# A change to a kernel

A Trainium2 kernel in Tile. Each change is traced through the code before it is run; then its result is given, and at the end why.

## The inputs

From the reference program:

~~~python
D_MODEL = 1024
BATCH = 1
SEQ = 512
DEPTH = 2
HEAD_DIM = 64
DSW_GROUPS = ((128, 1), (512, 4), (2048, 16))
DSW_HEADS_PER_GROUP = 4
DSW_HEADS = DSW_HEADS_PER_GROUP * len(DSW_GROUPS)
SB_HEADS = D_MODEL // (4 * HEAD_DIM)
W_A = DSW_HEADS * HEAD_DIM
W_B = SB_HEADS * HEAD_DIM
OUT_A = DSW_HEADS_PER_GROUP * HEAD_DIM
OUT_B = W_B
N_IN = 3 * W_A + 3 * W_B + 2 * D_MODEL
BLOCK = 128
D_FF = 2816
CONV_WIDTH = 3
RMS_EPS = 1e-6
N_MEM = 256
EPS = 1e-6
SC_WIDTH = D_MODEL // 2
SC_GROUPS = 8
CONV_K = 3
POOL_WIDTH = D_MODEL // 2
POOL_WINDOWS = (2, 4, 8, 16)
POOL_GROUP = POOL_WIDTH // len(POOL_WINDOWS)
EVEN_IN = 3 * SC_WIDTH + POOL_WIDTH
EVEN_MIX = SC_WIDTH + POOL_WIDTH
ML_HEADS = 4
ML_HEAD_DIM = 128
ML_WIDTH = ML_HEADS * ML_HEAD_DIM
ML_CHUNK = 64
MLA_HEADS = 8
QK_NOPE = 64
QK_ROPE = 32
V_DIM = 64
Q_LORA = 384
KV_LORA = 256
MLA_WIDTH = MLA_HEADS * V_DIM
Q_BLOCK = 128
ROPE_THETA = 10000.0
ODD_SPLIT = tuple(int(v) for v in np.cumsum(ODD_SIZES)[:-1])
def setup_inputs(seed=0):
    out = dict(first_inputs(seed))
    for name, value in second_inputs(seed + 1).items():
        if name != "x":
            out[name + "_2"] = value
    return out
def setup_inputs(seed=0):
    import zlib
    import numpy as np
    out = dict(_drawn_inputs(seed))
    spreads = {}
    factors = {'b_gate': 8.0,
     'conv_b': 4.266,
     'norm_xattn_g_2': 8.0,
     'mem_norm_g_2': 5.883,
     'od_q_norm_g_2': 8.0,
     'od_kv_norm_g_2': 8.0,
     'od_ml_norm_g_2': 3.228}
    for name, (base, spread) in spreads.items():
        noise = np.random.default_rng([zlib.crc32(name.encode()), seed]).standard_normal(out[name].shape)
        drawn = base * np.exp(spread * noise) if base else spread * noise
        out[name] = __import__('jax').numpy.asarray(drawn.astype(out[name].dtype))
    for name, factor in factors.items():
        out[name] = (out[name] * factor).astype(out[name].dtype)
    return out
~~~

## The kernel

This version passes the check below. Parts that the changes do not touch are left out, as marked.

~~~python
import concourse.bass as bass
import concourse.tile as tile
from concourse import mybir
F32 = mybir.dt.float32
F32R = mybir.dt.float32r
I32 = mybir.dt.int32
AF = mybir.ActivationFunctionType
ALU = mybir.AluOpType
AX = mybir.AxisListType
MUL, ADD, SUB, MAX = ALU.mult, ALU.add, ALU.subtract, ALU.max
P = 128
S = 512
# ... lines 13 to 29 left out
def dsl(start, n, step=1):
    return bass.ds(start, n, step=step)
class Ctx:
# ... lines 33 to 35 left out
        self.pc = pool("const")
# ... lines 37 to 43 left out
        self.later = []
# ... lines 45 to 47 left out
    def t(self, name="t", dt=F32, shape=(P, S)):
        return self.pg.tile(list(shape), dt, tag="t", bufs=self.NT, name=self.nm(name))
    def ps(self, shape=(P, S)):
        return self.pps.tile(list(shape), F32, tag="ps", bufs=8, name=self.nm("ps"))
    def small(self, name, shape, dt=F32, bufs=4):
        n = 1
        for s in shape[1:]:
            n *= s
        tag = f"s{n}"
        return self.pg.tile(list(shape), dt, tag=tag, bufs=8, name=self.nm(name))
# ... lines 58 to 60 left out
        self.raw, self.hl, self.todo = {}, {}, []
        self.nsplit = 0
    def _load(self):
        i = self.loaded
        c = self.chunks[i]
        t = self.pw.tile([P, 2048], F32, tag="raw", bufs=3, name=self.nm("raw"))
# ... lines 67 to 70 left out
        self.raw[i] = v
        self.loaded += 1
    def _start_split(self):
# ... lines 74 to 78 left out
        if c["own"]:
            hi, lo = (Parts([self.t(s, F32R) for _ in range(c["kc"] // 2)]) for s in ("hi", "lo"))
        else:
            hi, lo = (self.pw.tile([P, 2048], F32R, tag=s, bufs=2, name=self.nm(s))[:, 0:n].rearrange("p (k c) -> p k c", k=c["kc"])
                      for s in ("hi", "lo"))
        self.hl[i] = (hi, lo)
        nc, raw = self.nc, self.raw[i]
        g = lambda t, v: v(t) if callable(v) else t[v]
        def cp(d, s):
            def f():
                nc.scalar.activation(g(hi, d), g(raw, s), AF.Copy)
                nc.vector.tensor_tensor(g(lo, d), g(raw, s), g(hi, d).bitcast(F32), op=SUB)
            return f
        if c["split"] is None:
# ... lines 93 to 95 left out
        else:
            if c["zero"]:
                nc.gpsimd.memset(hi[c["zero"]].bitcast(F32), 0.0)
                nc.gpsimd.memset(lo[c["zero"]].bitcast(F32), 0.0)
            self.todo = [cp(d, s) for d, s in c["split"]]
        self.nsplit += 1
    def pump(self, npieces=None):
        if npieces is None:
# ... lines 104 to 110 left out
    def _pieces(self, npieces):
        while npieces > 0:
# ... lines 113 to 116 left out
            self.todo.pop(0)()
            npieces -= 1
            if not self.todo:
                self.raw.pop(self.nsplit - 1)
    ahead = 1
    ticks = 2
    def next(self, name, ticks=2):
        i = self.cur
        assert self.chunks[i]["name"] == name, (self.chunks[i]["name"], name)
        self.hl.pop(i - 2, None)
# ... lines 127 to 131 left out
        return self.hl.pop(i)
# ... lines 133 to 135 left out
    def step(self):
        for g in list(self.bgs):
            if g not in self.bgs:
                continue
# ... lines 140 to 155 left out
    def tick(self, *evacs):
        self.pump()
        later, self.later = self.later, []
        for e in evacs:
            self.evac(e)
        for f in later:
# ... lines 162 to 164 left out
    def settle(self):
        later, self.later = self.later, []
        for f in later:
# ... lines 168 to 178 left out
    def split(self, src, name, scale=None):
        nc = self.nc
        h = self.t(name + "h", F32R)
        l = self.t(name + "l", F32R)
        n = src.shape[-1]
        hv, lv = h[:, 0:n], l[:, 0:n]
        if scale is None:
            nc.scalar.activation(hv, src, AF.Copy)
            nc.vector.tensor_tensor(lv, src, hv.bitcast(F32), op=SUB)
        else:
            nc.scalar.activation(hv, src, AF.Copy, scale=scale)
            nc.vector.scalar_tensor_tensor(lv, src, scale, hv.bitcast(F32), op0=MUL, op1=SUB)
        return hv, lv
class Parts:
    def __init__(self, tiles):
        self.tiles = [t.rearrange("p (k c) -> p k c", k=2) for t in tiles]
    def __getitem__(self, at):
        p, k, c = at
        if isinstance(k, slice):
            return self.tiles[k.start // 2][p, :, c]
        return self.tiles[k // 2][p, k % 2, c]
def slice_k(a, b):
    return (slice(None), slice(a, b), slice(None))
def chunk(name, dma, kc, rc, oc=None, split=None, zero=None):
    return dict(name=name, dma=dma, kc=kc, rc=rc, oc=oc or rc, split=split, zero=zero, own=False)
# ... lines 204 to 206 left out
def make_plan(a):
# ... lines 208 to 226 left out
    for l in range(2):
# ... lines 228 to 239 left out
        else:
# ... lines 241 to 245 left out
            pl.append(chunk("cg", [(sl(0, 128), wv[:, :, 2312:2440]), (sl(128, 8), wv[:, :, 2048:2056]), (sl(136, 32), wv[:, :, 2696:2728])],
                            8, 168, oc=256, zero=sl(128, 128),
                            split=[((al, slice(k, k + 4), slice(0, 128)),) * 2 for k in (0, 4)]
# ... lines 249 to 252 left out
            ukv["split"] = [(lambda t, k=k, s=s: t[:, k, 512 * s:512 * s + 512].rearrange("p (h c) -> p h c", h=8),
# ... lines 254 to 256 left out
            for i in range(2):
                src = a["od_w_uq_2"][0][:, 384 * i:384 * i + 384].rearrange("(k p) c -> p k c", p=P)
                sp = [(lambda t, d0=d0, n=n: t.rearrange("p k (h c) -> p k h c", h=4)[:, :, :, d0:d0 + n],
                       lambda t, s0=s0, n=n: t.rearrange("p k (h c) -> p k h c", h=4)[:, :, :, s0:s0 + n])
                      for d0, s0, n in ((0, 0, 96), (96, 80, 16), (112, 64, 16))]
                pl.append(chunk("uq", [(slice_k(0, 3), src)], 3, 384, oc=512, split=sp))
# ... lines 263 to 277 left out
def ffn_plan(wu, wd):
    pl = []
    for f0, f1 in FPARTS:
        for f in range(f0, f1, 2):
            pl.append(wchunk("fa", wu, 0, 8, 128 * f))
            pl.append(wchunk("fv", wu, 0, 8, 2816 + 128 * f))
        for i in range(4):
            pl.append(wchunk("fd", wd, 128 * f0, f1 - f0, 256 * i))
    return pl
class Kern(Ctx):
    NT = 44
    def setup(self):
        nc, a, pc = self.nc, self.a, self.pc
        self.x = [pc.tile([P, S], F32, tag=f"x{j}", name=f"x{j}") for j in range(KT)]
        self.cst = pc.tile([P, NCST], F32, tag="cst", name="cst")
        self.prm = pc.tile([P, NPRM], F32, tag="prm", name="prm")
        nc.scalar.dma_start(self.prm[:, 0:16], a["prm"][:, 0:16])
        first = self.chunks[0]["dma"]
        raw = self.pw.tile([P, 2048], F32, tag="raw", bufs=3, name="raw0").rearrange("p (k c) -> p k c", k=KT)
        self.raw[0] = raw
        self.loaded = 1
# ... lines 299 to 304 left out
        self.tri = self.cst[:, C_TRI:C_TRI + 128]
        self.caus = self.cst[:, C_CAUS:C_CAUS + 128]
        self.ones = pc.tile([P, P], F32, tag="ones", name="ones")
        nc.vector.memset(self.ones, 1.0)
        self.nones = pc.tile([P, P], F32, tag="nones", name="nones")
        nc.vector.memset(self.nones, -1.0)
        w = pc.tile([P, 4], F32, tag="warm", name="warm")
        nc.scalar.activation(w, self.ones[:, 0:4], AF.Copy)
    def setup2(self):
# ... lines 314 to 319 stand in the diff
        nc.gpsimd.tensor_tensor(self.gfm, self.pcol("norm_f", 0, 8), self.pcol("norm_mix_g_2", 0, 8), op=MUL)
    def pcol(self, name, i, n=1):
        c = PCOL[name] + i
        return self.prm[:, c:c + n]
    def norm_begin(self, gain, gain2=None):
        self.norm_ready = False
        self.ngain, self.ngain2 = gain, gain2
        self.xh, self.xl = [None] * KT, [None] * KT
        self.sqs = [[], []]
    def sumsq(self, src, slot, scale=None, apart=False, to=0, dve=False):
        nc = self.nc
        n = src.shape[-1]
        acc = self.sqs[slot]
        q = self.t("sq")[:, 0:n]
        if scale is None:
# ... lines 335 to 337 left out
        if not acc or apart:
            acc.append(q)
        else:
            (nc.vector if dve else nc.gpsimd).tensor_tensor(acc[to], acc[to], q, op=ADD)
    def norm_tile(self, j):
        g = self.ngain(j)
        self.xh[j], self.xl[j] = self.split(self.x[j], "x", scale=g)
        dve = j == KT - 1
        self.sumsq(self.x[j], 0, dve=dve)
        if self.ngain2 is not None:
            self.sumsq(self.x[j], 1, scale=self.ngain2(j), dve=dve)
    def rsqrt(self, v, n, out=None):
        nc = self.nc
        t = self.small("ri", [P, n], I32, bufs=6)
        nc.vector.tensor_single_scalar(t, v.bitcast(I32), 1, op=ALU.logical_shift_right)
        y = self.small("ry", [P, n], bufs=6)
        nc.vector.tensor_scalar(y.bitcast(I32), t, -1.0, float(0x5f3759df), op0=MUL, op1=ADD)
        q = self.small("rq", [P, n], bufs=6)
        out = y if out is None else out
# ... lines 357 to 361 left out
    def colsum(self, sq, nt, perm, dim):
# ... lines 363 to 365 left out
        tk = [slice(T * P, (T + 1) * P) for T in range(nt)] + ([dsl(j, P, 4) for j in range(nt)] if perm else [])
        for i, t in enumerate(tk):
            for b, q in enumerate(sq):
                nc.tensor.matmul(ps[:, i:i + 1], lhsT=q[:, t], rhs=self.ones[:, 0:1], start=(b == 0), stop=(b == len(sq) - 1))
        v = self.small("v", [P, n], bufs=6)
        nc.vector.tensor_scalar(v, ps[:, 0:n], 1.0 / dim, EPS, op0=MUL, op1=ADD)
        return v
    def rows(self, r, nt):
        ps = self.ps()
        for T in range(nt):
            self.nc.tensor.matmul(ps[:, T * P:(T + 1) * P], lhsT=r[:, T:T + 1].to_broadcast([P, P]), rhs=self.ident, start=True, stop=True)
        return ps[:, 0:nt * P]
    def norm_gen(self, perm=False, rows=True):
        nc = self.nc
        v = self.colsum(self.sqs[0], 4, perm, D)
        n = v.shape[-1]
        two = self.ngain2 is not None
        u = self.colsum(self.sqs[1], 4, False, D) if two else None
        rcol = self.pc.tile([P, 8], F32, tag="rcol", bufs=2, name=self.nm("rcol"))
        r = self.rsqrt(v, n, None if two else rcol[:, 0:n])
        yield
        if two:
            psf = self.rows(r, 4)
            self.Rf = self.t("Rf")
            nc.scalar.copy(self.Rf, psf)
            r2 = self.small("r2", [P, 4], bufs=6)
# ... lines 392 to 398 left out
        if rows:
            ps = self.rows(rcol, 4)
            self.Rb = self.pc.tile([P, S], F32, tag="Rb", bufs=2, name=self.nm("Rb"))
            nc.scalar.copy(self.Rb, ps)
        self.norm_ready = True
    def unit(self, ps, hl, nt, ks, first=True, last=True, xs=None, k0=0):
        hi, lo = hl
        xh, xl = xs or (self.xh, self.xl)
        for k in ks:
            self.mm3(ps, hi[:, k, nt * P:(nt + 1) * P], lo[:, k, nt * P:(nt + 1) * P], xh[k0 + k], xl[k0 + k],
                     first and k == ks[0], last and k == ks[-1])
    def unit_tok(self, ps, hl, toks, xs=None, rhs=None):
        hi, lo = hl
        xh, xl = xs or (self.xh, self.xl)
        n = len(xh)
        for k in range(n):
            r = (slice(None), k, slice(None)) if rhs is None else None
            rh, rl = (hi[r], lo[r]) if rhs is None else rhs(k)
            self.mm3(ps, xh[k][:, toks], xl[k][:, toks], rh, rl, k == 0, k == n - 1)
    def late_pair(self, hl, early, late, xs=None, mid=None):
# ... lines 419 to 422 left out
        if mid is not None:
            self.bg(mid)
            next(mid)
        for i, k in enumerate(late):
# ... lines 427 to 442 left out
    def mixer1(self, l):
        nc = self.nc
        va = [self.pv.tile([P, 4, 2, 3, 64], F32, tag="va", bufs=3, name=self.nm("va")) for _ in range(3)]
        for g in range(3):
            nc.gpsimd.memset(va[g][:, :, :, 1], 1.0)
        vb = self.pv.tile([P, 4, 256], F32, tag="vb", bufs=1, name=self.nm("vb"))
        qT, kT = {}, {}
        def ev_q(dst, key, scale, perm):
            def f(nt, ps):
                t = self.t("q")
                dst[(key, nt)] = t
# ... lines 454 to 458 left out
                if scale is None:
# ... lines 460 to 463 left out
        def v_chunk(name, dst, perm):
            hl = self.next(name, 4)
            for j in range(4):
                p = self.ps()
                self.unit_tok(p[:, 0:256], hl, dsl(j, P, 4) if perm else slice(j * P, (j + 1) * P))
                def ev(p=p, j=j):
                    o, i = dst[:, j], p[:, 0:256]
                    if dst is not vb:
                        o, i = o[:, :, dsl(0, 2, 2)], i.rearrange("p (a b c) -> p a b c", a=2, b=2)
                    c = 4 + j if perm else j
                    nc.scalar.activation(o, i, AF.Copy, scale=self.rcol[:, c:c + 1])
# ... lines 475 to 478 left out
            self.tick(lambda: ev(0, p[0]), lambda: ev(1, p[1]))
            self.first_pair(self.next("kb"), ev_q(kT, "b", None, False), self.norm_gen(perm=True))
        else:
            self.first_pair(self.next("qb"), ev_q(qT, "b", 0.125, False), self.norm_gen(perm=True))
            self.pair("kb", ev_q(kT, "b", None, False))
        v_chunk("vb", vb, False)
        assert self.norm_ready and not self.pending
        oB = []
        gB = self.bg(self.mixer_b(qT, kT, vb, oB))
        st = dict(S={}, m={})
        gS = []
        for g in range(3):
            self.pair(f"q{g}", ev_q(qT, g, 0.125, g > 0))
            self.pair(f"k{g}", ev_q(kT, g, None, g > 0))
            gS.append(self.bg(self.mixer_a_scores(g, qT, kT, st)))
        v_chunk("v0", va[0], False)
        for g in gS:
            self.finish(g)
        gE = self.bg(self.mixer_a_exp(st))
# ... lines 498 to 501 left out
        gA = self.bg(self.mixer_a(va, st, oA))
        ga, gb = [], []
        def ev_g(dst):
            def f(nt, ps):
                t = self.t("g")
                c = 16 * l + (8 if dst is gb else 0) + len(dst)
                dst.append(t)
                nc.vector.tensor_tensor(t, ps, self.Rb, op=MUL)
                nc.scalar.activation(t, t, AF.Tanh, scale=0.5, bias=self.hbias[:, c:c + 1])
# ... lines 511 to 518 left out
        for i in range(4):
            hl = self.next("br")
            for nt in range(2):
# ... lines 522 to 525 left out
                def ev(pa=pa, pb=pb, j=j):
# ... lines 527 to 529 left out
                    def sp():
                        h, lo = self.split(ga[j], "m", scale=0.5)
                        mh.append(h)
                        ml.append(lo)
                    self.later.append(sp)
# ... lines 535 to 538 left out
    def mixer_b(self, qT, kT, vb, oB):
# ... lines 540 to 542 left out
        for hp in range(2):
            po = None
            for hh in range(2):
# ... lines 546 to 548 left out
                z = [self.ps() for _ in range(3)]
                sp = [self.t("sp") for _ in range(3)]
                wid = (512, 512, 256)
                for kt in (0, 1, 3, 2):
                    b, o, n = seg[kt]
                    nc.tensor.matmul(z[b][:, o:o + n], lhsT=k[rs, kt * P:(kt + 1) * P], rhs=q[rs, kt * P:S],
                                     start=(kt != 3), stop=False, skip_group_check=True)
                for b in range(3):
                    nc.scalar.activation(sp[b][:, 0:wid[b]], z[b][:, 0:wid[b]], AF.Abs)
                for b in range(3):
                    nc.scalar.activation(sp[b][:, 0:wid[b]], sp[b][:, 0:wid[b]], AF.Exp, scale=-1.0)
                for b in range(3):
                    nc.scalar.activation(sp[b][:, 0:wid[b]], sp[b][:, 0:wid[b]], AF.Ln, bias=1.0)
                yield
                for b in range(3):
                    nc.vector.scalar_tensor_tensor(sp[b][:, 0:wid[b]], z[b][:, 0:wid[b]], 0.0, sp[b][:, 0:wid[b]], op0=MAX, op1=ADD)
                sg = {kt: sp[b][:, o:o + n] for kt, (b, o, n) in seg.items()}
                for kt in range(4):
                    d = sg[kt][:, 0:P]
                    nc.gpsimd.affine_select(out=d, in_=d, pattern=[[1, P]], compare_op=ALU.is_gt, fill=0.0, base=0, channel_multiplier=-1)
                acc = [self.t("acc"), self.t("acc")]
                a2, a1 = acc[0][:, 0:256], acc[1][:, 0:384]
                nc.gpsimd.tensor_copy(a2[:, 0:P], sg[2][:, 0:P])
                nc.gpsimd.tensor_tensor(a2[:, P:256], sg[2][:, P:256], sg[3], op=ADD)
# ... lines 573 to 592 stand in the diff
                for kt in range(4):
                    nc.tensor.matmul(po[rs, kt * P:S], lhsT=vb[:, kt, h * 64:(h + 1) * 64], rhs=ag[kt], start=(kt == 0), stop=(kt == 3))
                if hh == 1:
                    oB.append(self.split(po, "oB"))
    def mixer_a_scores(self, g, qT, kT, st):
        nc = self.nc
        m = self.small("m", [P, 4, 4, 2], bufs=3)
        st["m"][g] = m
        jobs = [((0, 1), 0), ((2, 3), 0)]
        if g == 0:
            jobs += [((1, 2), 1), ((3,), 1)]
            nc.gpsimd.memset(m[:, 0, :, 1], NEG)
        for Ts, prev in jobs:
            n = len(Ts)
            w = n * 256
            for par in range(2):
                ps = self.ps()
                rs = slice(64 * par, 64 * par + 64)
                for i, T in enumerate(Ts):
                    for hp in range(2):
                        c = (2 * i + hp) * P
                        nc.tensor.matmul(ps[:, c:c + P], lhsT=qT[(g, hp)][rs, T * P:(T + 1) * P],
                                         rhs=kT[(g, hp)][rs, (T - prev) * P:(T - prev + 1) * P], start=True, stop=True)
                s = self.t("S")
                for i, T in enumerate(Ts):
                    for hp in range(2):
                        st["S"][(g, T, prev, 2 * hp + par)] = s[:, (2 * i + hp) * P:(2 * i + hp + 1) * P]
                bias = self.bias[:, (g + 1 if g else prev), 256 * par:256 * par + 256]
                for i in range(n):
                    nc.vector.tensor_tensor(s[:, 256 * i:256 * i + 256], ps[:, 256 * i:256 * i + 256], bias, op=ADD)
                nc.vector.tensor_reduce(m[:, Ts[0]:Ts[0] + n, dsl(par, 2, 2), prev],
                                        s[:, 0:w].rearrange("p (t h k) -> p t h k", t=n, h=2), axis=AX.X, op=MAX)
            yield
    def mixer_a_exp(self, st):
        nc = self.nc
        m = st["m"]
        m0 = self.small("m0", [P, 4, 4])
        mp = self.small("mp", [P, 4, 4])
        nc.vector.tensor_tensor(m0, m[0][:, :, :, 0], m[0][:, :, :, 1], op=MAX)
        for T in range(4):
            nc.gpsimd.dma_start(mp[32 * T:32 * T + 32, :, :], m0[:, T, :])
        mq = self.small("mq", [P, 4, 4])
        nc.vector.tensor_tensor(mq, m[1][:, :, :, 0], m[2][:, :, :, 0], op=MAX)
        yield
        yield
        nc.vector.tensor_tensor(mq, mq, mp, op=MAX)
        nc.vector.tensor_scalar(mq, mq, -1.0, None, op0=MUL)
        mn = self.small("mn", [P, 4, 4])
        for T in range(4):
            nc.gpsimd.dma_start(mn[:, T, :], mq[32 * T:32 * T + 32, :, :])
        for n, key in enumerate(self.a_order):
            g, T, _ = key
            for h in range(4):
                s = st["S"][key + (h,)]
                nc.scalar.activation(s, s, AF.Exp, bias=(mn if g == 0 else mq)[:, T, h:h + 1])
            st["n"] = n + 1
            if n % 2:
                yield
    a_order = [(g, T, 0) for g in (1, 2) for T in range(4)] + [(0, T, 0) for T in range(4)] + [(0, T, 1) for T in range(1, 4)]
    def mixer_a(self, va, st, oA):
        nc = self.nc
        def normalize(hp, po):
            o = self.t("oA")
            rec = self.t("rec")
            for hh in range(2):
                a, b = slice(64 * hh, 64 * hh + 64), slice(64 - 64 * hh, 128 - 64 * hh)
                for c in (slice(0, 256), slice(256, 512)):
                    nc.vector.reciprocal(rec[a, c], po[hh][b, c])
                    yield
                nc.vector.tensor_tensor(o[a], po[hh][a], rec[a], op=MUL)
            oA[hp] = self.split(o, "oA")
        norms = []
        for hp in range(2):
            po = [self.ps(), self.ps()]
            prev = []
            started = [False, False]
            def pv(items):
                for key, hh, pt in items:
                    g, T, pr = key
                    v = va[g][:, T - pr, hp].rearrange("p a c -> p (a c)")[:, 64 * hh:64 * hh + 128]
                    o = po[hh][:, T * P:(T + 1) * P] if g == 0 else po[hh][:, dsl(T, P, 4)]
                    nc.tensor.matmul(o, lhsT=v, rhs=pt, start=not started[hh], stop=False, skip_group_check=True)
                    started[hh] = True
            keys = list(self.a_order)
            while keys or prev:
                cur = []
                while st.get("n", 0) < min(len(self.a_order), len(self.a_order) - len(keys) + 8):
                    yield
                for _ in range(2):
# ... lines 682 to 686 left out
                    for i, key in enumerate(pk):
                        for hh in range(2):
                            nc.tensor.transpose(pt[:, (2 * i + hh) * P:(2 * i + hh + 1) * P], st["S"][key + (2 * hp + hh,)], self.ident)
                    ts = self.t("pt")
                    n = 256 * len(pk)
                    nc.scalar.copy(ts[:, 0:n], pt[:, 0:n])
                    for i, key in enumerate(pk):
                        for hh in range(2):
                            cur.append((key, hh, ts[:, (2 * i + hh) * P:(2 * i + hh + 1) * P]))
                pv(prev)
                prev = cur
                yield
            norms.append(self.bg(normalize(hp, po)))
# ... lines 700 to 702 left out
    def ffn(self, l, after, conv):
        nc = self.nc
        first = True
        for f0, f1 in FPARTS:
            end = f1 == FPARTS[-1][1]
            ah, al = [], []
            for f in range(f0, f1, 2):
                g = []
                def ev_a(nt, ps, f=f, g=g):
                    t = self.t("a")
                    nc.vector.tensor_tensor(t, ps, self.Rb, op=MUL)
                    if conv:
                        c = l * 66 + f + nt
                        y = self.t("y")
                        nc.scalar.activation(y, t, AF.Identity, scale=self.pcol("conv_w", c + 44), bias=self.pcol("conv_b", l * 22 + f + nt))
                        nc.vector.scalar_tensor_tensor(y[:, 1:S], t[:, 0:S - 1], self.pcol("conv_w", c + 22), y[:, 1:S], op0=MUL, op1=ADD)
                        nc.vector.scalar_tensor_tensor(y[:, 2:S], t[:, 0:S - 2], self.pcol("conv_w", c), y[:, 2:S], op0=MUL, op1=ADD)
# ... lines 720 to 725 left out
                def ev_v(nt, ps, g=g):
                    nc.vector.tensor_tensor(g[nt], ps, g[nt], op=MUL)
                    h, lo = self.split(g[nt], "act")
                    ah.append(h)
                    al.append(lo)
# ... lines 731 to 743 left out
            for i in range(4):
                hl = self.next("fd")
                if i == 0:
# ... lines 747 to 750 left out
                    continue
# ... lines 752 to 757 left out
    def mem_norm(self):
        nc = self.nc
        mem = self.mem_load()
        for _ in range(6):
# ... lines 762 to 772 left out
        self.mr = self.pc.tile([P, 2], F32, tag="mr", name="mr")
        nc.vector.tensor_copy(self.mr, r)
        self.mRb = self.pc.tile([P, 256], F32, tag="mRb", name="mRb")
        nc.scalar.copy(self.mRb, ps)
        yield from self.mem_split(0, mem)
    def mem_load(self):
        mem = self.pv.tile([P, 2064], F32, tag="big", bufs=2, name=self.nm("mem"))[:, 0:2048].rearrange("p (k t) -> p k t", k=KT)
        self.nc.gpsimd.dma_start(mem, self.a["memT"])
        return mem
    def mem_split(self, l, mem):
        nc = self.nc
        mh, ml = [], []
        for j in range(0, KT, 2):
            h, lo = self.t("memh", F32R), self.t("meml", F32R)
            for i in range(2):
                hv, lv = h[:, 256 * i:256 * i + 256], lo[:, 256 * i:256 * i + 256]
                g = self.pcol("mem_norm_g_2", 8 * l + j + i)
                nc.scalar.activation(hv, mem[:, j + i], AF.Copy, scale=g)
                nc.vector.scalar_tensor_tensor(lv, mem[:, j + i], g, hv.bitcast(F32), op0=MUL, op1=SUB)
# ... lines 792 to 795 left out
    def mem_k(self):
        nc = self.nc
        self.xk = self.pv.tile([P, 4, 256], F32, tag="xk", bufs=2, name=self.nm("xk"))
# ... lines 799 to 805 left out
    def mem_v(self, done=None):
        nc = self.nc
        self.xv = self.pv.tile([P, 2, 512], F32, tag="xv", bufs=1, name=self.nm("xv"))
        for i in range(2):
            hl = self.next("mkv")
            for T in range(2):
# ... lines 812 to 814 left out
                nc.scalar.activation(self.xv[:, T, 256 * i:256 * i + 256], p[:, 0:256], AF.Copy, scale=self.mr[:, T:T + 1])
            if done is not None:
                done[0] = 2 * i + 2
    def even(self):
# ... lines 819 to 825 left out
        def window(g, u):
            w = POOLW[g]
            s, k = u, 1
            while k < w:
                n = self.t("s")
                nc.gpsimd.tensor_copy(n[:, 0:k], s[:, 0:k])
                nc.vector.tensor_tensor(n[:, k:S], s[:, k:S], s[:, 0:S - k], op=ADD)
# ... lines 833 to 837 left out
            nc.vector.scalar_tensor_tensor(o[:, w:S], s[:, w:S], 1.0 / w, u[:, w:S], op0=MUL, op1=SUB)
            nc.vector.tensor_tensor(o[:, 0:w], s[:, 0:w], c, op=MUL)
            nc.vector.tensor_tensor(o[:, 0:w], o[:, 0:w], u[:, 0:w], op=SUB)
            d[g] = self.split(o, "d")
# ... lines 842 to 850 left out
        def pool():
# ... lines 852 to 860 left out
            for g in range(4):
                o = self.t("yb")
                nc.scalar.activation(o, ps[g], AF.Copy, scale=self.pcol("ev_pool_scale_2", g))
                cat[4 + g] = self.split(o, "yb")
        for i in range(2):
# ... lines 866 to 871 left out
            def ev_xa(nt, ps, gc=gc, y=y, i=i):
# ... lines 873 to 876 left out
                nc.scalar.activation(t, u, AF.Copy, scale=self.pcol("ev_conv_w_2", 8 + c))
                nc.vector.scalar_tensor_tensor(t[:, 1:S], u[:, 0:S - 1], self.pcol("ev_conv_w_2", 4 + c), t[:, 1:S], op0=MUL, op1=ADD)
                nc.vector.scalar_tensor_tensor(t[:, 2:S], u[:, 0:S - 2], self.pcol("ev_conv_w_2", c), t[:, 2:S], op0=MUL, op1=ADD)
                nc.gpsimd.tensor_tensor(t, t, self.Rb, op=MUL)
                y[nt] = t
            def ev_gb(nt, ps, y=y, i=i):
                nc.vector.tensor_tensor(y[nt], ps, y[nt], op=MUL)
                cat[2 * i + nt] = self.split(y[nt], "ya")
# ... lines 885 to 899 left out
    def out_proj(self, name, cat, ks=range(8), late=2):
        xs = ([c[0] for c in cat], [c[1] for c in cat])
        ks = list(ks)
        for i in range(4):
            hl = self.next(name)
            if i == 0:
# ... lines 906 to 909 left out
                continue
# ... lines 911 to 916 left out
    def xattn(self, l):
# ... lines 918 to 923 left out
        A, B = {}, {}
        def scores(h):
            pm = self.small("xm", [P, 4])
            sm = self.small("xm", [P, 4])
            s = [self.t("xs") for _ in range(2)]
# ... lines 929 to 935 left out
            for T in range(4):
                c = slice((T % 2) * 256, (T % 2) * 256 + 256)
                nc.scalar.activation(s[T // 2][:, c], ps[T // 2][:, c], AF.Exp, bias=pm[:, T:T + 1], scale=self.rcol[:, T:T + 1],
                                     accum_out=sm[:, T:T + 1])
            A[h] = s, sm
        def weights(h):
            s, sm = A[h]
            nc.vector.reciprocal(sm, sm)
            for T in range(4):
                v = s[T // 2][:, (T % 2) * 256:(T % 2) * 256 + 256]
                nc.vector.tensor_scalar(v, v, sm[:, T:T + 1], None, op0=MUL)
        def turn(h):
            s, _ = A.pop(h)
            pt = []
            for kb in range(2):
# ... lines 951 to 955 left out
                nc.scalar.copy(t, p)
                pt.append(t)
            B[h] = pt
        def values(h):
            pt = B.pop(h)
# ... lines 961 to 963 left out
            out[h] = self.split(p, "xo")
        def heads():
            done = 0
            for i in range(9):
                while i < 4 and i not in q:
                    yield
                while done < min(i - 2, ok[0], 4):
                    values(done)
                    done += 1
# ... lines 973 to 978 left out
                if done == 4:
                    return
                yield
        def ev(i):
            def f(nt, ps):
                t = self.t("xq")
                nc.scalar.activation(t, ps, AF.Copy, scale=128 ** -0.5)
# ... lines 986 to 1002 left out
    def rope_table(self):
        nc = self.nc
        pi = self.t("pi", I32)
        nc.gpsimd.dma_start(pi, self.a["pos"].broadcast_to([P, S]))
# ... lines 1007 to 1021 left out
        self.rope = self.pc.tile([P, S], F32, tag="rope", name="rope")
# ... lines 1023 to 1028 left out
    def odd(self):
# ... lines 1030 to 1035 left out
        def ev_c(dst, base, gname, key):
            def f(nt, ps):
                t = self.t("c")
                nc.vector.tensor_tensor(t, ps, self.Rb, op=MUL)
                dst[base + nt] = self.split(t, "c", scale=self.pcol(gname, base + nt))
                save, self.sqs = self.sqs, [sq[key], None]
# ... lines 1042 to 1057 left out
        rr = {}
        def norms():
# ... lines 1060 to 1062 left out
            kr = self.t("kr")
            nc.scalar.copy(kr[64:128], kd[64:128])
            rr["kr"] = kr
            yield
            rr["kc"] = self.pc.tile([P, 4], F32, tag="rkc", name="rkc")
            v = self.colsum(sq["kv"], 4, False, 256)
            u = self.colsum(sq["q"], 4, False, 384)
            self.rsqrt(v, 4, rr["kc"])
            yield
            ps = self.rows(rr["kc"], 4)
            rr["kv"] = self.t("Rkv")
            nc.scalar.copy(rr["kv"], ps)
# ... lines 1075 to 1079 left out
            rr["q"] = tq
# ... lines 1081 to 1094 left out
        xs = ([c[0] for c in ckv_s], [c[1] for c in ckv_s])
        mv = pv.tile([P, 2064], F32, tag="big", bufs=2, name="mv")[:, 0:2048].rearrange("p (t c) -> p t c", t=4)
        for i in range(4):
            p = self.ps()
            for k in range(2):
                self.mm3(p, hl[0][:, k, i * P:(i + 1) * P], hl[1][:, k, i * P:(i + 1) * P], xs[0][k], xs[1][k], k == 0, k == 1)
            for hh in range(2):
                t = self.t("kT")
                kT[2 * i + hh] = t
                nc.vector.tensor_tensor(t[0:64], p[64 * hh:64 * hh + 64], rr["kv"][64 * hh:64 * hh + 64], op=MUL)
                nc.scalar.copy(t[64:128], rr["kr"][64:128])
            self.tick()
        for T in range(4):
            p = self.ps()
            for k in range(2):
                tk = slice(T * P, (T + 1) * P)
                self.mm3(p, xs[0][k][:, tk], xs[1][k][:, tk], hl[0][:, k, 512:1024], hl[1][:, k, 512:1024], k == 0, k == 1)
            nc.scalar.activation(mv[:, T], p, AF.Copy, scale=rr["kc"][:, T:T + 1])
            self.tick()
        ha = [None] * 4
        gm = None
        for i in range(2):
            hl = self.next("uq", 4)
            for hh in range(4):
# ... lines 1119 to 1123 left out
                nc.vector.tensor_tensor(t, p, rr["q"], op=MUL)
                self.tick()
        gm = self.bg(self.mla(qT, kT, mv, ha))
        vm = pv.tile([P, 2064], F32, tag="big", bufs=2, name="vm").rearrange("p (t h c) -> p t h c", t=4, h=4)
# ... lines 1128 to 1131 left out
        rh = self.small("rh", [P, 4])
# ... lines 1133 to 1150 left out
        for i in range(2):
            hl = self.next("vm", 4)
            for T in range(4):
                p = self.ps()
                self.unit_tok(p[:, 0:256], hl, slice(T * P, (T + 1) * P))
                def ev(p=p, T=T, i=i):
                    nc.scalar.activation(vm[:, T, 2 * i:2 * i + 2, 0:128], p[:, 0:256].rearrange("p (h c) -> p h c", h=2), AF.Copy,
# ... lines 1158 to 1181 left out
        while hm[1] is None:
# ... lines 1183 to 1203 left out
                self.pump()
                self.x_add(2 * c + nt, ps)
                self.step()
    def mla(self, qT, kT, mv, ha):
        nc = self.nc
        qseg = {0: (0, 0, 128), 2: (0, 128, 384), 1: (1, 0, 256), 3: (2, 0, 512)}
        kseg = {0: (0, 0, 512), 1: (1, 0, 384), 3: (1, 384, 128), 2: (2, 0, 256)}
        wid = (512, 256, 512)
        kwid = (512, 512, 256)
        Ps, PTs, po = {}, {}, {}
        def s1(h):
            z = [self.ps() for _ in range(3)]
            mx = self.small("mx", [P, 4], bufs=8)
            sm = self.small("mx", [P, 4], bufs=8)
            pr = [self.t("P") for _ in range(3)]
            for T in range(4):
                b, o, n = qseg[T]
                nc.tensor.matmul(z[b][:, o:o + n], lhsT=qT[h][:, T * P:(T + 1) * P], rhs=kT[h][:, 0:n], start=True, stop=True)
            for T in range(4):
                b, o, n = qseg[T]
                dg = z[b][:, o + n - P:o + n]
                nc.vector.tensor_tensor(dg, dg, self.caus, op=ADD)
                nc.vector.tensor_reduce(mx[:, T:T + 1], z[b][:, o:o + n], axis=AX.X, op=MAX)
            nc.vector.tensor_scalar(mx, mx, -1.0, None, op0=MUL)
            for T in range(4):
                b, o, n = qseg[T]
                nc.scalar.activation(pr[b][:, o:o + n], z[b][:, o:o + n], AF.Exp, bias=mx[:, T:T + 1], accum_out=sm[:, T:T + 1])
            Ps[h] = pr, sm
        def weigh(h):
            pr, sm = Ps[h]
            nc.vector.reciprocal(sm, sm)
            for T in range(4):
                b, o, n = qseg[T]
                nc.vector.tensor_scalar(pr[b][:, o:o + n], pr[b][:, o:o + n], sm[:, T:T + 1], None, op0=MUL)
        def s2(h):
            pr, _ = Ps.pop(h)
            pts = []
            for bank in range(3):
                p = self.ps()
                for kt in range(4):
                    b, o, n = kseg[kt]
                    if b != bank:
                        continue
                    for T in range(kt, 4):
                        qb, qo, _ = qseg[T]
                        nc.tensor.transpose(p[:, o + (T - kt) * P:o + (T - kt + 1) * P], pr[qb][:, qo + kt * P:qo + (kt + 1) * P], self.ident)
                t = self.t("PT")
                nc.scalar.copy(t[:, 0:kwid[bank]], p[:, 0:kwid[bank]])
                pts.append(t)
            PTs[h] = pts
        def s3(h):
            pts = PTs.pop(h)
            rs = slice(64 * (h % 2), 64 * (h % 2) + 64)
            if h % 2 == 0:
                po[0] = self.ps()
            for kt in range(4):
                b, o, n = kseg[kt]
                nc.tensor.matmul(po[0][rs, kt * P:S], lhsT=mv[:, kt, h * 64:(h + 1) * 64], rhs=pts[b][:, o:o + n], start=(kt == 0), stop=(kt == 3))
            if h % 2 == 1:
                ha[h // 2] = self.split(po[0], "ha")
        for i in range(11):
            if i >= 3:
                s3(i - 3)
            if 2 <= i <= 9:
                s2(i - 2)
            if 1 <= i <= 8:
                weigh(i - 1)
            if i < 8:
                s1(i)
            yield
    def mlstm_gates(self, gt, out):
        nc = self.nc
        f = gt[32:36]
        al = self.prm
        gb = lambda r: self.prm[r, PCOL["gate_bias"]:PCOL["gate_bias"] + 1]
        iv = self.t("iv")[0:4]
# ... lines 1280 to 1286 left out
        nc.scalar.activation(e, e, AF.Exp, scale=-1.0)
        nc.scalar.activation(e, e, AF.Ln, bias=1.0)
        yield
        yield
        nc.vector.scalar_tensor_tensor(lf, fv, 0.0, e, op0=ALU.min, op1=SUB)
# ... lines 1292 to 1296 left out
        nc.vector.tensor_tensor(av, iv, F, op=SUB)
# ... lines 1298 to 1303 left out
        nc.scalar.activation(en, en, AF.Exp, scale=-1.0)
        nc.gpsimd.tensor_scalar(en, en, 2.0, 0.0, op0=MUL, op1=ADD)
        for _ in range(8):
            yield
        p = self.ps()
        for i, r in enumerate((av, en)):
            for T in range(4):
                nc.tensor.transpose(p[:, (4 * i + T) * 4:(4 * i + T) * 4 + 4], r[:, T * P:(T + 1) * P], self.ident[0:4, 0:4])
        cols = self.pc.tile([P, 2, 4, 4], F32, tag="mcols", name="mcols")
        nc.vector.tensor_copy(cols.rearrange("p a t h -> p (a t h)"), p[:, 0:32])
        out["cols"], out["M"] = cols, Mv
    def mlstm(self, qm, km, vm, g4, so, hm, nv):
# ... lines 1316 to 1319 left out
        SW, NM, H = {}, {}, {}
        def s1(h):
            pm = self.ps()
            nc.tensor.matmul(pm, lhsT=self.ident[0:4, h:h + 1].to_broadcast([4, P]), rhs=Mv, start=True, stop=True)
            w = [self.t("w") for _ in range(3)]
            for kt in range(4):
                b, o, n = seg[kt]
                nc.scalar.activation(w[b][:, o:o + n], pm[:, kt * P:S], AF.Exp, scale=-1.0, bias=cols[:, 0, kt, h:h + 1])
                d = w[b][:, o:o + P]
                nc.gpsimd.affine_select(out=d, in_=d, pattern=[[1, P]], compare_op=ALU.is_ge, fill=0.0, base=0, channel_multiplier=-1)
            for bank in range(3):
                z = self.ps()
                for kt in range(4):
                    b, o, n = seg[kt]
                    if b == bank:
                        nc.tensor.matmul(z[:, o:o + n], lhsT=km[h][:, kt * P:(kt + 1) * P], rhs=qm[h][:, kt * P:S], start=True, stop=True)
                nc.vector.tensor_tensor(w[bank][:, 0:wid[bank]], z[:, 0:wid[bank]], w[bank][:, 0:wid[bank]], op=MUL)
            SW[h] = w
        def s2(h):
            w = SW.pop(h)
            num = [self.ps(), self.ps()]
            for T in range(4):
                o_ = num[T // 2][:, (T % 2) * 129:(T % 2) * 129 + 129]
                for kt in range(T + 1):
                    b, o, n = seg[kt]
                    nc.tensor.matmul(o_, lhsT=w[b][:, o + (T - kt) * P:o + (T - kt + 1) * P], rhs=vm[:, kt, h, :],
                                     start=(kt == 0), stop=(kt == T))
            den = self.small("den", [P, 4], bufs=8)
            for t2 in range(2):
                d = num[t2][:, dsl(128, 2, 129)]
                nc.vector.tensor_scalar(den[:, 2 * t2:2 * t2 + 2], d, 2.0, None, op0=MUL)
            nc.vector.scalar_tensor_tensor(den, den, -1.0, den, op0=MUL, op1=MAX)
            nc.vector.tensor_tensor(den, den, cols[:, 1, :, h], op=MAX)
            nc.vector.reciprocal(den, den)
            o = self.t("hm")
            for T in range(4):
                nc.vector.scalar_tensor_tensor(o[:, T * P:(T + 1) * P], num[T // 2][:, (T % 2) * 129:(T % 2) * 129 + 128],
                                               den[:, T:T + 1], so[T][:, h * P:(h + 1) * P], op0=MUL, op1=MUL)
            q = self.t("hq")
            nc.scalar.activation(q, o, AF.Square)
            ms = self.small("ms", [P, 4], bufs=8)
            nc.vector.tensor_reduce(ms, q.rearrange("p (t c) -> p t c", t=4), axis=AX.X, op=ADD)
            nc.vector.tensor_scalar(ms, ms, 1.0 / 128, EPS, op0=MUL, op1=ADD)
            H[h] = o, ms
# ... lines 1364 to 1368 left out
        def s3(h):
            o, _ = H.pop(h)
            p = self.ps()
            for T in range(4):
                nc.tensor.transpose(p[:, T * P:(T + 1) * P], o[:, T * P:(T + 1) * P], self.ident)
            hm[h] = self.split(p, "hm", scale=self.pcol("od_ml_norm_g_2", h))
        n1 = n2 = n3 = n4 = 0
        while n4 < 4:
            if n4 < n3 - (n3 < 4):
                s3(n4)
                n4 += 1
            was = n2
            if n2 < min(n1, nv[0]):
                s2(n2)
# ... lines 1383 to 1390 left out
    def down_final(self, ah, al):
# ... lines 1392 to 1394 left out
        for half in range(2):
            tk = slice(256 * half, 256 * half + 256)
            xs = ([h[:, tk] for h in ah], [lo[:, tk] for lo in al])
            sums = self.sqs[0] = []
            for j in range(KT):
# ... lines 1400 to 1413 left out
                nc.scalar.activation(x, x, AF.Copy, scale=self.pcol("final_norm_g_2", j))
# ... lines 1415 to 1417 left out
    def final(self, half, tk, sums):
# ... lines 1419 to 1427 left out
        nc.scalar.copy(R, ps)
        for n, j in enumerate((0, 5, 1, 6, 2, 3, 7, 4)):
# ... lines 1430 to 1437 left out
    def program(self, stop=99):
# ... lines 1439 to 1442 left out
        for j in range(KT):
            self.xh[j], self.xl[j] = self.split(self.x[j], "x", scale=self.ngain(j))
# ... lines 1445 to 1453 left out
        self.nc.vector.tensor_tensor(sq[0], sq[0], sq.pop(), op=ADD)
        self.setup2()
        with tc.tile_pool(name="v1", bufs=1) as self.pv:
            self.bias = self.pv.tile([P, 4, S], F32, tag="bias", name="bias")
            nc.gpsimd.dma_start(self.bias, self.a["bias"])
# ... lines 1459 to 1463 left out
        with tc.tile_pool(name="v2", bufs=1) as self.pv:
# ... lines 1465 to 1493 left out
def host_constants():
# ... lines 1495 to 1502 left out
    for g, w in enumerate(POOLW):
# ... lines 1504 to 1552 left out
~~~

## The check

Each version is built for the chip and then run in the instruction-level simulator with its race detector on. The run must end, and the outputs must be finite and agree with the reference within bounds. A version can fail by a data race, a semaphore race, a deadlock, NaN or inf, wrong values, a read of memory that it has not written, or a refusal by the build. The simulator fills memory that was never written with NaN and refuses most reads of bytes that still belong to an earlier tile. Tile gives a tile its slot at its first write; tiles of one tag take their slots in the order in which the code first writes them, while other ready work may be reordered; a deadlock over slots is found when the kernel is built.

## Change 1, to the kernel above

~~~diff
--- before.py
+++ after.py
@@ -314,6 +314,10 @@
         nc, a, pc = self.nc, self.a, self.pc
         nc.gpsimd.dma_start(self.prm[:, 16:NPRM], a["prm"][:, 16:NPRM])
         nc.gpsimd.dma_start(self.cst, a["cst"])
+        self.tri_r = pc.tile([P, P], F32R, tag="trir", name="trir")
+        nc.gpsimd.tensor_copy(self.tri_r, self.tri)
+        self.nones_r = pc.tile([P, P], F32R, tag="nonesr", name="nonesr")
+        nc.gpsimd.tensor_copy(self.nones_r, self.nones)
         self.hbias = pc.tile([P, 32], F32, tag="hbias", name="hbias")
         nc.gpsimd.tensor_scalar(self.hbias, self.pcol("b_gate", 0, 32), 0.5, 0.0, op0=MUL, op1=ADD)
         self.gfm = pc.tile([P, KT], F32, tag="gfm", name="gfm")
@@ -573,20 +577,32 @@
                 nc.gpsimd.tensor_copy(a1[:, 0:P], sg[1][:, 0:P])
                 nc.gpsimd.tensor_tensor(a1[:, P:384], sg[1][:, P:384], a2, op=ADD)
                 yield
-                later = {0: a1, 1: a2, 2: sg[3]}
+                sph, spl, ach, acl = {}, {}, {}, {}
+                for kt in (2, 1, 0):
+                    sph[kt], spl[kt] = self.split(sg[kt], "sp")
+                for kt, v in ((1, a2), (0, a1)):
+                    ach[kt], acl[kt] = self.split(v, "acc")
+                yield
                 at = [self.t("at") for _ in range(3)]
                 for kt in (0, 1, 3, 2):
                     b, o, n = seg[kt]
-                    nc.tensor.matmul(z[b][:, o:o + n], lhsT=self.tri, rhs=sg[kt], start=False, stop=(kt == 3), skip_group_check=True)
-                    if kt < 3:
-                        nc.tensor.matmul(z[b][:, o + P:o + n], lhsT=self.nones, rhs=later[kt], start=False, stop=True, skip_group_check=True)
+                    if kt == 3:
+                        nc.tensor.matmul(z[b][:, o:o + n], lhsT=self.tri, rhs=sg[kt], start=False, stop=True, skip_group_check=True)
+                        continue
+                    for v in (sph, spl):
+                        nc.tensor.matmul(z[b][:, o:o + n], lhsT=self.tri_r, rhs=v[kt], start=False, stop=False, skip_group_check=True)
+                    if kt == 2:
+                        nc.tensor.matmul(z[b][:, o + P:o + n], lhsT=self.nones, rhs=sg[3], start=False, stop=True, skip_group_check=True)
+                        continue
+                    for v in (ach, acl):
+                        nc.tensor.matmul(z[b][:, o + P:o + n], lhsT=self.nones_r, rhs=v[kt], start=False, stop=(v is acl), skip_group_check=True)
                 for b in range(3):
                     nc.scalar.activation(at[b][:, 0:wid[b]], z[b][:, 0:wid[b]], AF.Exp)
                 ag = {kt: at[b][:, o:o + n] for kt, (b, o, n) in seg.items()}
                 for kt in range(4):
                     d = ag[kt][:, 0:P]
                     nc.gpsimd.affine_select(out=d, in_=d, pattern=[[1, P]], compare_op=ALU.is_gt, fill=0.0, base=0, channel_multiplier=-1)
-                del z, sp, sg, acc, a1, a2, later
+                del z, sp, sg, acc, a1, a2, sph, spl, ach, acl
                 yield
                 if po is None:
                     po = self.ps()
~~~

### Trace

1. The diff, in order.
 - `setup2`: two new `const` tiles, `tri_r` and `nones_r`, [128,128] F32R, 512 bytes per partition each, filled by `nc.gpsimd.tensor_copy`.
 - `mixer_b`: the dict `later` goes. Five `self.split` calls come in (`sg[2]`, `sg[1]`, `sg[0]`, `a2`, `a1`), each taking two tiles of tag "t", and one new `yield` follows.
 - `mixer_b` matmuls: the `tri` product for kt 0, 1, 2 becomes two F32R matmuls. The `nones` product for kt 0, 1 becomes two. kt 3, and the kt 2 product with `sg[3]`, stay F32.
 - `del`: names the new dicts instead of `later`.

2. Who writes `tri_r` and `nones_r` before their first read? `self.tri` is a view of `self.cst`, whose DMA `nc.gpsimd.dma_start(self.cst, a["cst"])` stands just above the copy. `self.nones` is filled in `setup` by `nc.vector.memset(self.nones, -1.0)`. Tile tracks both writes and places the semaphores. `self.setup2()` is called before pool "v1" opens and before `mixer_b`. Source and destination are SBUF, so GpSimd may do the copy. Closed; 1 KiB of growth is small.

3. Shapes and PSUM ranges. The widths `wid = (512, 512, 256)` and the kt 0..3 block structure give lengths 512, 384, 256, 128 for kt 0, 1, 2, 3, with kt 1 and kt 3 in one bank.
 - kt 0: the `tri_r` rhs is 512 wide and the output `o:o+n` is 512. `ach[0]` is 384 wide against `o+P:o+n` = 384.
 - kt 1: 384 against 384. `ach[1]` is 256 against 256.
 - kt 2: 256 against 256. `sg[3]` is 128 against 128.
 `split` cuts `h[:, 0:n]` from `src.shape[-1]`, so the views match. Every operand begins at partition 0 and no output exceeds one bank.

4. Do the accumulation flags still hold? The score matmuls start with `start=(kt != 3)`, and every added matmul has `start=False`, so it adds where the bits are set. The Trainium skill's PSUM page says a matmul without `first_mm` accumulates where the bit is set, and that `last_mm` has no observable effect. On the chip, moving `stop` is therefore harmless. ScalarE and VectorE read `z` before these matmuls; Tile orders accesses by bank. No bank conflict is found.

5. Are the values right? `hi` is the rounded copy, and `lo` is `src - hi` computed from the F32 view of the rounded `hi`. Both are multiplied by `tri_r` and by a constant -1.0, and summed. For kt 0 the sum is tri·(hi+lo) + (-1)·(ach+acl), the earlier expression to small rounding. `split` reads `sg` after the `affine_select` that masks its diagonal block, and reads `a1`, `a2` after their adds. Closed.

6. Tag "t" slots. The class has `NT = 44`, and `split` does `self.t(name + "h", F32R)` and `self.t(name + "l", F32R)`. Before the change a head held `sp` 3, `acc` 2 and `at` 3: 8 tiles. Now at the end of the split block it holds `sp` 3, `acc` 2 and ten split tiles: 15, and up to 18 with `at`. `NT` is not altered. Is there room for ten more?

7. Tiles live beside `mixer_b`. `xh`, `xl` are 16 tiles: `norm_tile` makes them, and each q, k, v and gate chunk of mixer1 reads them, so none is released early. `qT`, `kT` for "b" are 2 + 2 = 4, read by later heads. `mixer_a_scores` makes one "S" per (job, par): group 0 has 4 jobs and makes 8 tiles; groups 1 and 2 make 4 each; total 16. They stay until the transposes of `mixer_a`, whose second `hp` still reads them. `oB` holds 2 after head 1.

8. A schedule by hand. The body of `step` and `pair` is left out; with the default `ticks=2` two steps per pair are taken, and four per `v_chunk`. With four yields per head, head 1 reaches its splits near step 7, when group 0 has about 6 "S" tiles: 16 + 4 + 6 + q0/k0 4 + part of q1 2 + `sp` and `acc` 5 = 37, leaving 7 slots for ten tiles. Head 2 reaches them near step 11, with 12 "S": 16 + 4 + 12 + `oB` 2 + q2 2 + 5 = 41, leaving 3 for ten.

9. Does that count contradict the passing code? With three yields per head and 8 tiles, head 3 falls near step 12: 16 + 4 + 12 + 2 + 2 + 8 = 44. That agrees with `NT = 44`, so the old schedule sits about at the limit by this estimate.

10. Can the waiting tile be served by reordering? Tiles of one tag are first written in code order, so when the fourth split tile of head 2 finds no slot, every later "t" tile waits behind it. What could free a slot?
 - `xh`, `xl` need the later q, k, v and gate chunks, and the evacuations of the q, k and gate chunks write new "t" tiles.
 - "S" needs the `pt` tiles of `mixer_a`, which are also later.
 - `sp` and `acc` need the matmuls that read the split tiles still lacking.
 - q/k "b" are needed by heads not yet run.
 Each release stands behind a first write that is itself behind the blocked one: a cycle over slots. The added `yield` makes it worse, since it stretches `mixer_b` into the time when all 16 "S" are live.

11. The `del` list. `v` still names `spl` after the last trip (kt 2 is last), so if releases go by Python references three more tiles persist for a while. The finding does not rest on it.

12. Weighing. Operands, shapes, flags and arithmetic close. What remains is ten more "t" tiles per head in a ring of 44 that was already nearly full. The exact step schedule is in omitted lines, so the count is an estimate, but the overrun is several tiles. The forecast is a slot deadlock found at the build; if the hidden stepping spares it, the version would pass, with the split tiles as the riskiest access.

Verdict before the run: it deadlocks (chance of passing: 29 in 100).

### Result

The version deadlocked.

~~~text
DeadlockException: Deadlock detected!
Tile spl187_1150 (needed by I-1152, InstTensorTensor from kernel.py::187) is waiting for a slot of tag 't' of pool 'g' (bufs=44); all of that tag's slots are held by S112_750, S114_759, S120_808, S122_817, S139_885, S141_894, S148_950, S150_956, S166_1031, S168_1040, S174_1089, S176_1098, acc171_1078, acc172_1079, oBh156_1002, oBl157_1003, q155_996, q170_1069, q181_1139, q53_351, q55_355, sp161_1009, sp162_1010, sph182_1141, sph184_1145, sph186_1149, spl183_1142, spl185_1146, xh11_121, xh13_127, xh15_131, xh17_137, xh1_99, xh5_107, xh7_111, xh9_117, xl10_118, xl12_122, xl14_128, xl16_132, xl18 [cut]
Tile raw220_1371 (needed by I-1372, InstDMACopy from kernel.py::70) is waiting for a slot of tag 'raw' of pool 'w' (bufs=3); all of that tag's slots are held by raw126_856, raw154_994, raw180_1137.
If the tiles on a line above must be live at the same time, raise bufs= for their tag or give some of them another tag.
  line 1565, in kernel: with tile.TileContext(nc) as tc:
~~~

## Trying a fix

Steps 6 to 8 and 10 found this fault. Tile `spl187_1150`, the low half of `sg[0]`, waits in tag 't' (bufs=44); its printed holders, a list that is cut, include `sph182`, `spl183`, `sph184`, `spl185` and `sph186`. A repair must multiply each split pair before the next, which needs no larger pool.

~~~diff
--- before.py
+++ after.py
@@ -573,28 +573,25 @@
                 acc = [self.t("acc"), self.t("acc")]
                 a2, a1 = acc[0][:, 0:256], acc[1][:, 0:384]
+                def fold(kt, w, src):
+                    b, o, n = seg[kt]
+                    hl = self.split(src, "sp")
+                    for i in range(2):
+                        nc.tensor.matmul(z[b][:, o + n - src.shape[-1]:o + n], lhsT=w, rhs=hl[i], start=False,
+                                         stop=(w is self.nones_r and i == 1), skip_group_check=True)
+                fold(0, self.tri_r, sg[0])
                 nc.gpsimd.tensor_copy(a2[:, 0:P], sg[2][:, 0:P])
                 nc.gpsimd.tensor_tensor(a2[:, P:256], sg[2][:, P:256], sg[3], op=ADD)
+                fold(2, self.tri_r, sg[2])
                 nc.gpsimd.tensor_copy(a1[:, 0:P], sg[1][:, 0:P])
                 nc.gpsimd.tensor_tensor(a1[:, P:384], sg[1][:, P:384], a2, op=ADD)
                 yield
-                sph, spl, ach, acl = {}, {}, {}, {}
-                for kt in (2, 1, 0):
-                    sph[kt], spl[kt] = self.split(sg[kt], "sp")
-                for kt, v in ((1, a2), (0, a1)):
-                    ach[kt], acl[kt] = self.split(v, "acc")
-                yield
                 at = [self.t("at") for _ in range(3)]
-                for kt in (0, 1, 3, 2):
-                    b, o, n = seg[kt]
-                    if kt == 3:
-                        nc.tensor.matmul(z[b][:, o:o + n], lhsT=self.tri, rhs=sg[kt], start=False, stop=True, skip_group_check=True)
-                        continue
-                    for v in (sph, spl):
-                        nc.tensor.matmul(z[b][:, o:o + n], lhsT=self.tri_r, rhs=v[kt], start=False, stop=False, skip_group_check=True)
-                    if kt == 2:
-                        nc.tensor.matmul(z[b][:, o + P:o + n], lhsT=self.nones, rhs=sg[3], start=False, stop=True, skip_group_check=True)
-                        continue
-                    for v in (ach, acl):
-                        nc.tensor.matmul(z[b][:, o + P:o + n], lhsT=self.nones_r, rhs=v[kt], start=False, stop=(v is acl), skip_group_check=True)
+                fold(1, self.tri_r, sg[1])
+                fold(0, self.nones_r, a1)
+                fold(1, self.nones_r, a2)
+                b, o, n = seg[3]
+                nc.tensor.matmul(z[b][:, o:o + n], lhsT=self.tri, rhs=sg[3], start=False, stop=True, skip_group_check=True)
+                b, o, n = seg[2]
+                nc.tensor.matmul(z[b][:, o + P:o + n], lhsT=self.nones, rhs=sg[3], start=False, stop=True, skip_group_check=True)
                 for b in range(3):
                     nc.scalar.activation(at[b][:, 0:wid[b]], z[b][:, 0:wid[b]], AF.Exp)
@@ -603,5 +600,5 @@
                     d = ag[kt][:, 0:P]
                     nc.gpsimd.affine_select(out=d, in_=d, pattern=[[1, P]], compare_op=ALU.is_gt, fill=0.0, base=0, channel_multiplier=-1)
-                del z, sp, sg, acc, a1, a2, sph, spl, ach, acl
+                del z, sp, sg, acc, a1, a2
                 yield
                 if po is None:
~~~

Each pair is multiplied before the next is written, so its slots can return without a later first write. With `sg[0]` and `sg[2]` folded around the `acc` writes, a head needs at most five 't' slots before `at`, as `sp` and `acc` took originally. Dropping the added `yield` restores the old interleaving. Remaining risks are the 1 KiB of new constants, whose space total rests on left-out lines, and the F32R products, which no completed run has tested. Both look small. Chance of passing: 86 in 100.

The patched version passed the check.

The run confirms that the repaired head fits in 44 slots; it does not show the peak of five, and the patched version was not run on a chip. The patch cures the fault for the check, keeps the F32R products, and gives up the added `yield` and the single batch of splits. No hunk was tested alone. "A repair must multiply each split pair before the next" is too strong: the message also offers more `bufs` or another tag.

## Why change 1 failed

Two rules decide: tiles of one tag are first written in code order, and under `tc.manual_schedule()` each engine issues its instructions in the order written, so a slot counts as free only if neither its last access nor anything written before that access on its engine needs a later first write. Before the change the matmuls read `sg`, `a1` and `a2` directly. No new tile of the head stood between `acc` and those matmuls, so the five held tiles could go before `at` was written.

On a chip. The build stops while the instructions are being ordered, so no program exists and nothing reaches a chip.

The trace in hindsight. Steps 6 to 8 and 10 reached the true cause, and the passing run at an unchanged `NT = 44` bears it out.

False: step 8 gives head 2 `oB` tiles plus "16 + 4 + 12", 41 held; q/k "b" is 2 there and the newer q tiles are 3, so 40. Its head 1 estimate, 7 slots for ten, did not stop the run.

Step 9's 44 carries the same 4; with 2 it is 42. Its 8, like the 8 and the 18 of step 6, also adds `at` to tiles whose last readers come before `at` is written, so those tiles need not be held together.

Step 7 says that `norm_tile` makes `xh` and `xl`. The tiles in the list come from the loop in `program`: their numbers run xh9, xl10, xh11, xl12, with no `sq` tile between, and `norm_tile` would make one after each pair.

Step 10: "fourth split tile" is the sixth, and at the fault 12 "S" are live, not yet "all 16". "`sp` and `acc` need the matmuls" fails: of these only `sg[3]` is read by matmuls. The `acc` tiles and the other `sg` wait for their own splits, and the third `sp` is already gone from the list.

Step 6's "15" overlooks those releases: once all five splits are written, at most the ten split tiles and the `sp` tile with `sg[3]` have to stay.

Steps 8 and 9 rested on the left-out `step`, step 3 on the left-out `seg`. The failing result settled the doubt on room.

To carry over. When a change adds tiles to a shared tag, recount live tiles at each first write in code order, crediting a release only after the last access, and compare the peak with `bufs`.
